# A change to a kernel

A Trainium2 kernel in raw Bass for eight cores. Each change is traced through the code before it is run; then its result is given, and at the end why.

## The inputs

From the reference program:

~~~python
D_MODEL = 2048
BATCH = 4
SEQ = 2048
DEPTH = 1
HEAD_DIM = 64
ATTN_HEADS = D_MODEL // 128
KV_HEADS = ATTN_HEADS // 4
Q_DIM = ATTN_HEADS * HEAD_DIM
KV_DIM = KV_HEADS * HEAD_DIM
WINDOW = 128
ATTN_BLOCK = 128
ROPE_THETA = 10000.0
D_INNER = D_MODEL
SSM_HEAD_DIM = 64
SSM_HEADS = D_INNER // SSM_HEAD_DIM
SSM_GROUPS = 4
D_STATE = 128
CONV_WIDTH = 4
CHUNK = 128
CONV_DIM = D_INNER + 2 * SSM_GROUPS * D_STATE
FFN_HIDDEN = -(-(8 * D_MODEL) // (3 * 256)) * 256
PLE_DIM = 256
IN_DIM = Q_DIM + 2 * KV_DIM + D_INNER + CONV_DIM + SSM_HEADS + 2 * D_MODEL
NORM_EPS = 1e-6
SSM_NORM_EPS = 1e-5
def setup_inputs(seed: int = 0) -> dict:
    key = jax.random.key(seed)
    ks = jax.random.split(key, 24)
    L = DEPTH
    ones_noise = lambda k, shape: 1.0 + 0.05 * jax.random.normal(k, shape, jnp.float32)
    dt0 = jnp.exp(jax.random.uniform(ks[5], (L, SSM_HEADS), jnp.float32, np.log(1e-3), np.log(1e-1)))
    return {
        "x": jax.random.normal(ks[0], (BATCH, SEQ, D_MODEL), jnp.float32),
        "p": jax.random.normal(ks[1], (DEPTH, BATCH, SEQ, PLE_DIM), jnp.float32),
        "positions": jnp.tile(jnp.arange(SEQ, dtype=jnp.int32)[None], (BATCH, 1)),
        "g_mix": ones_noise(ks[2], (L, D_MODEL)),
        "w_in": _dense(ks[3], (L, D_MODEL, IN_DIM), D_MODEL),
        "conv_w": _dense(ks[4], (L, CONV_WIDTH, CONV_DIM), CONV_WIDTH),
        "conv_b": 0.02 * jax.random.normal(ks[6], (L, CONV_DIM), jnp.float32),
        "dt_bias": dt0 + jnp.log(-jnp.expm1(-dt0)),
        "a_log": jnp.log(jax.random.uniform(ks[7], (L, SSM_HEADS), jnp.float32, 1.0, 16.0)),
        "d_skip": ones_noise(ks[8], (L, SSM_HEADS)),
        "g_ssd": ones_noise(ks[9], (L, D_INNER)),
        "sinks": 0.5 * jax.random.normal(ks[10], (L, ATTN_HEADS), jnp.float32),
        "w_attn_br": _dense(ks[11], (L, Q_DIM, D_MODEL), Q_DIM),
        "w_ssd_br": _dense(ks[12], (L, D_INNER, D_MODEL), D_INNER),
        "w_o": _dense(ks[13], (L, D_MODEL, D_MODEL), D_MODEL),
        "g_ffn": ones_noise(ks[14], (L, D_MODEL)),
        "w_gate": _dense(ks[15], (L, D_MODEL, FFN_HIDDEN), D_MODEL),
        "w_up": _dense(ks[16], (L, D_MODEL, FFN_HIDDEN), D_MODEL),
        "w_down": _dense(ks[17], (L, FFN_HIDDEN, D_MODEL), FFN_HIDDEN),
        "g_ple": ones_noise(ks[18], (L, D_MODEL)),
        "w_ple_gate": _dense(ks[19], (L, D_MODEL, D_MODEL), D_MODEL),
        "w_ple_proj": _dense(ks[20], (L, PLE_DIM, D_MODEL), PLE_DIM),
        "g_final": ones_noise(ks[21], (D_MODEL,)),
    }
~~~

## The kernel

This version passes the check below. Parts that the changes do not touch are left out, as marked.

~~~python
import math
import numpy as np
from contextlib import ExitStack
import concourse.bass as bass
import concourse.mybir as mybir
from concourse.bass_utils import run_bass_kernel_spmd
F32 = mybir.dt.float32
BF16 = mybir.dt.bfloat16
I32 = mybir.dt.int32
ALU = mybir.AluOpType
AF = mybir.ActivationFunctionType
AX = mybir.AxisListType
D = 2048
KC = 16
# ... lines 15 to 51 left out
class Banks:
    def __init__(self, banks, full, free):
        self.banks, self.full, self.free = banks, full, free
        self.n = 0
        self.at = {}
        self.given = {k: 0 for k in free}
        self.frees = []
        self.bk = {}
        self.fresh = 0
    def use(self, banks):
        self.banks, self.fresh = banks, self.n
    def claim(self, key, by):
        u = self.n
        self.n += 1
        assert key not in self.at, key
        self.given[by] += 1
        self.at[key] = u
        self.frees.append((by, self.given[by]))
        before = None
        if u - self.fresh >= len(self.banks):
            who, value = self.frees[u - len(self.banks)]
            before = (self.free[who], value)
        self.bk[key] = self.banks[(u - self.fresh) % len(self.banks)]
        return self.bk[key], before
    def bank(self, key):
        return self.bk[key]
    def filled(self, key):
        return self.at[key] + 1
    def freed(self, key):
        return self.frees[self.at[key]][1]
class Count:
    def __init__(self, sem):
        self.sem, self.n = sem, 0
    def up(self, ins):
        ins.then_inc(self.sem, 1)
        self.n += 1
        return self.n
# ... lines 89 to 103 left out
CONV_BLOCKS = [b for g in range(4) for b in (4 * g, 4 * g + 1, 4 * g + 2, 4 * g + 3, 16 + g, 20 + g)]
# ... lines 105 to 116 left out
def build(NT):
    TK = NT * 128
    MW = min(512, TK)
    NG = TK // MW
# ... lines 121 to 143 left out
    with st:
        AW = 53000
        A = Arena(st.enter_context(nc.sbuf_tensor("arena", [128, AW], F32))[:], AW)
        pb = [st.enter_context(nc.psum_tensor("pb%d" % i, [128, 512], F32)) for i in range(8)]
        def sem(name):
            return st.enter_context(nc.semaphore(name))
        cst = A.lo_alloc([128, CST_W], F32)
        def C(name, a=None, b=None):
            o, w = CST[name]
            if a is None:
                return cst[:, o:o + w]
            return cst[:, o + a:o + b]
# ... lines 156 to 163 left out
        UT = A.lo_alloc([128, KC, TK], BF16)
# ... lines 165 to 221 left out
        rstd = A.lo_alloc([128, TK], F32)
# ... lines 223 to 226 left out
        conv_m = conv_buffers()
        HI_C = A.hi
        A.hi = m
        szb = [A.alloc([128, MW], F32) for _ in range(4)]
# ... lines 231 to 278 left out
        s_end = {x: sem("stage_end_" + x) for x in ("pe", "act", "dve", "pool")}
# ... lines 280 to 282 left out
        s_acc_act = sem("acc_free_act")
        s_acc_dve = sem("acc_free_dve")
# ... lines 285 to 303 left out
        s_dve = sem("dve_step")
# ... lines 305 to 313 left out
        s_pt_act = sem("att_probs_t_free")
# ... lines 315 to 321 left out
        s_halo = sem("conv_halo")
        s_conv = sem("conv_done")
        s_silu = sem("conv_silu")
        s_dd = sem("ssd_sums")
        s_ee = sem("ssd_exp")
        s_dd_act = sem("ssd_decay_free")
        s_mb = sem("ssd_tokens")
        s_mb_dve = sem("ssd_tokens_free_dve")
        s_yr = sem("ssd_out")
        s_yr_act = sem("ssd_out_free_act")
        s_yr_dve = sem("ssd_out_free_dve")
        s_tk = sem("ssd_b_copied")
        s_mt = sem("ssd_mt")
# ... lines 335 to 340 stand in the diff
        s_sq = sem("z_square")
        s_mg = sem("merge_done")
        s_h = [sem("h_landed%d" % m) for m in range(KC)]
        s_p = sem("p_landed")
# ... lines 345 to 354 left out
        s_out = sem("out_stored")
        acc = Banks(pb[0:4], s_acc, {"act": s_acc_act, "dve": s_acc_dve})
        aux = Banks(pb[4:7], s_aux, {"act": s_aux_act, "dve": s_aux_dve})
        stb = Banks(pb[7:8], s_st, {"dve": s_st_dve})
# ... lines 359 to 365 stand in the diff
        CH = {}
        LAST = []
        rope_units = {"p": [(b, 0) for b in range(2)],
                      "k": [(b, tg) for b in range(2) for tg in range(NG)],
                      "q": [(hp, tg) for hp in range(8) for tg in range(NG)]}
        ROPE0 = {"p": 0, "k": 2, "q": 2 + 2 * NG}
        conv_p_units = [(blk, tg) for tg in range(NG) for blk in (0, 1)] + [(blk, tg) for blk in CONV_BLOCKS if 2 <= blk < 20 for tg in range(NG)]
        conv_p_blocks = [b for b, tg in conv_p_units if tg == 0]
        conv_m_blocks = CONV_BLOCKS
        conv_m_units = [(blk, tg) for blk in conv_m_blocks for tg in range(NG)]
# ... lines 376 to 391 left out
        CONV0 = {"p": 0, "m": 20}
        zunits = [(fb, tg) for fb in range(12) for tg in range(NG)] + [(fb, tg) for tg in range(NG) for fb in range(12, 16)]
        NX, NZ = len(conv_m_units), len(zunits)
        T0 = 14
        NSQ = 8 * NT
# ... lines 397 to 411 stand in the diff
                 + [u for pc in range(4, 8) for what in ("ga", "ab", "gs", "sb") for u in quarter(what, pc)])
        NQUAD = 4 * NT
        assert MERGE[NQUAD + 4][0] == "ab"
# ... lines 415 to 424 left out
        def barrier(e, me, k):
            e.drain().then_inc(s_end[me], 1)
            all_ended(e, k)
        def all_ended(e, k):
            for x in ("pe", "act", "dve", "pool"):
                e.wait_ge(s_end[x], k)
        with nc.Block() as block:
            @block.tensor
            def _(e):
# ... lines 434 to 447 left out
                def proj(key, by, wb, cb, nk, src, tg):
                    bk = claim(acc, key, by)
                    for k in range(nk):
                        ins = e.matmul(out=bk[:, 0:MW], lhsT=wb[:, k, cb * 128:(cb + 1) * 128],
                                       rhs=(src[k][:, tg * MW:(tg + 1) * MW] if src is MG else src[:, k, tg * MW:(tg + 1) * MW]), start=(k == 0), stop=(k == nk - 1))
                    ins.then_inc(s_acc, 1)
# ... lines 454 to 470 left out
                def xbc(tag, n, units, src):
                    blk, tg = units[n]
# ... lines 473 to 523 left out
                def s1_tokens(s):
                    g, c = s // NT, s % NT
                    cs = slice(c * 128, (c + 1) * 128)
                    if c == 0:
                        e.wait_ge(s_silu, 5 * (g + 1))
                    bk = claim(aux, ("s1", s), "dve")[:].bitcast(BF16)
                    for i in range(4):
                        e.transpose(out=bk[:, i * 128:(i + 1) * 128], in_=XBX_p[g % 2][:, i, cs], identity=identb)
                    e.transpose(out=bk[:, 512:640], in_=XBB_p[:, g % 2, cs], identity=identb).then_inc(s_aux, 1)
                def s1_state(s):
                    g, c = s // NT, s % NT
                    bk = claim(stb, ("s1", g), "dve") if c == 0 else stb.bank(("s1", g))
                    e.wait_ge(s_aux_dve, aux.freed(("s1", s)))
                    e.matmul(out=bk[:, 0:512], lhsT=Btok_p[s % NS1], rhs=xw_p[s % NS1], start=(c == 0), stop=(c == NT - 1)).then_inc(s_s1, 1)
                def gate_proj(i):
                    fb, tg = zunits[i]
# ... lines 540 to 546 stand in the diff
                    g, c, q = ssd_at(u)
                    cs = slice(c * 128, (c + 1) * 128)
                    if c == 0:
                        e.wait_ge(s_silu, CONV0["m"] + 6 * (g + 1))
                    bk = claim(mbb, ("tk", u), "dve")
                    bt = bk[:].bitcast(BF16)
                    for i in range(4):
                        e.transpose(out=bt[:, i * 128:(i + 1) * 128], in_=XBX[:, 4 * g + i, cs], identity=identb)
                    e.transpose(out=bt[:, 512:640], in_=XBB[:, g, cs], identity=identb)
                    e.matmul(out=bk[:, 384:512], lhsT=XBB[:, g, cs], rhs=XBB[:, 4 + g, cs], start=True, stop=True).then_inc(s_mb, 1)
# ... lines 557 to 565 left out
                def ssd_state(u):
# ... lines 567 to 569 left out
                    e.wait_ge(s_mb_dve, mbb.freed(("tk", u)))
                    e.matmul(out=bk[:, 0:512], lhsT=Btok[k % 3], rhs=xw[k % 3], start=True, stop=True).then_inc(s_yr, 1)
                def ssd_out(u):
                    g, c, q = ssd_at(u)
                    cs = slice(c * 128, (c + 1) * 128)
                    bk = claim(yrb, ("y", u), "dve")
                    e.wait_ge(s_mt, u + 1)
                    e.wait_ge(s_mb_dve, mbb.freed(("tk", u - q)))
# ... lines 578 to 583 left out
                    ins.then_inc(s_yr, 1)
# ... lines 585 to 596 left out
                for t in range(TICKS):
# ... lines 598 to 622 left out
                    if t == MN_WIDE:
                        e.wait_ge(s_mrd, 1)
                        for tg in range(NG):
                            bk = claim(aux, ("mrs", tg), "act")
                            for ti in range(TPG):
                                i = tg * TPG + ti
                                ins = e.matmul(out=bk[:, ti * 128:(ti + 1) * 128], lhsT=C("ones"), rhs=rsd[:, i, :], start=True, stop=True)
                            ins.then_inc(s_aux, 1)
                    if t - 3 in S1_TICK:
                        s1_state(S1_TICK[t - 3][0] * NT + S1_TICK[t - 3][1])
                    if t in S1_TICK:
# ... lines 634 to 640 stand in the diff
                    if t < NX:
                        xbc("m", t, conv_m_units, UT)
                    elif t < NX + NZ:
                        gate_proj(t - NX)
                    if t == DTM["cum"]:
                        e.wait_ge(s_dt1, 6)
                        bk = claim(yrb, "cum", "act")
                        for ti in range(NT):
                            e.matmul(out=bk[:, ti * 64:ti * 64 + 32], lhsT=C("tri"), rhs=dtv_m[:, 1, ti, :], start=True, stop=True)
                            ins = e.matmul(out=bk[:, ti * 64 + 32:ti * 64 + 64], lhsT=C("ones"), rhs=dtv_m[:, 1, ti, :], start=True, stop=True)
                        ins.then_inc(s_yr, 1)
                    if 0 <= u - 4 < NSQ:
                        ssd_out(u - 4)
                    if 0 <= u - 3 < NSQ and ssd_at(u - 3)[2] == 0 and ssd_at(u - 3)[1] < NT - 1:
                        ssd_state(u - 3)
                    if 0 <= u < NSQ:
                        if u == 0:
                            e.wait_ge(s_dt1, 7)
# ... lines 659 to 665 stand in the diff
                    e.matmul(out=bk[:, 0:512].rearrange("p (h k) -> p h k", h=2), lhsT=identb, rhs=bc(amaskb[min(j, 1)].unsqueeze(1), [128, 2, 256]), start=True, stop=False)
                    for i in range(2):
                        ins = e.matmul(out=bk[:, i * 256:(i + 1) * 256], lhsT=QT[hh * 64:(hh + 1) * 64, 4 * b + 2 * half + i, j * 128:(j + 1) * 128],
                                       rhs=KT[hh * 64:(hh + 1) * 64, b, j * 128:j * 128 + 256], start=False, stop=(i == 1))
                    ins.then_inc(s_sc, 1)
                def probs_by_key(n):
                    bk = claim(ptb, n, "act")[:].bitcast(BF16)
# ... lines 673 to 677 left out
                def att_out(n):
                    j, b, hh = quads[n]
                    bk = claim(pvb, n, "act")
                    e.wait_ge(s_pt_act, ptb.freed(n))
                    for kb in range(2):
# ... lines 683 to 688 stand in the diff
                                              "gs": ("w_in", OFF_GS, KC, UT, "act"), "sb": ("w_ssd_br", 0, KC, XBX, "dve")}[what]
                    if cb == 0 and tg == 0:
# ... lines 691 to 702 stand in the diff
                        probs_by_key(t - 2)
                    if 0 <= t - 3 < NQUAD:
                        att_out(t - 3)
                    if cb == 1 and tg == NG - 1:
                        end_chunk(ci)
                barrier(e, "pe", 3)
                acc.use(pb[0:6])
                aux.use(pb[6:8])
                for pc in range(8):
                    wo, ci = chunk(("wo", pc), "w_o", 0, KC, pc * 256, (pc + 1) * 256)
                    for cb in range(2):
                        for tg in range(NG):
                            proj(("wo", pc * 2 + cb, tg), "dve", wo, cb, KC, MG, tg)
                    end_chunk(ci)
                def hsum(n, tg):
# ... lines 718 to 722 left out
                    e.matmul(out=bk[:, 0:MW], lhsT=C("ones"), rhs=ssum[:, tg, :], start=True, stop=True).then_inc(s_aux, 1)
                for gi, (ch0, gch) in enumerate(FGROUPS):
# ... lines 725 to 737 left out
                    for cp in range(4):
                        wdn, ci = chunk(("down", gi, cp), "w_down", ch0, ch0 + gch, cp * 512, (cp + 1) * 512)
                        e.wait_ge(s_acc_dve, acc.freed(("up", gi, gch // 2 - 1, 1, NG - 1)))
# ... lines 741 to 749 left out
                for i in range(NU + 2):
                    if i < NU:
                        m, tg = hunits_out[i]
                        pc = m // 2
                        if pc not in wpg and pc < 4:
                            wpg[pc], _ = chunk(("pg", pc), "w_ple_gate", 0, KC, pc * 256, (pc + 1) * 256)
                        elif pc not in wpg:
                            e.wait_ge(s_wx[pc - 4], 16)
# ... lines 758 to 809 left out
            def _(e):
                step = Count(s_act)
# ... lines 812 to 828 left out
                def evac(tag, n, bufs):
                    blk, tg = (conv_p_units if tag == "p" else conv_m_units)[n]
# ... lines 831 to 837 left out
                def silu(tag, blk, bufs):
                    b = CONV0[tag] + (conv_p_blocks if tag == "p" else conv_m_blocks).index(blk)
                    if tag == "m":
                        dst = XBX[:, blk, :] if blk < 16 else XBB[:, blk - 16, :]
                    else:
                        dst = XBX_p[blk // 4 % 2][:, blk % 4, :] if blk < 16 else XBB_p[:, blk % 2, :]
                        if blk >= 18:
                            e.wait_ge(s_aux, aux.filled(("s1", (blk - 18) * NT + NT - 1)))
                        elif blk >= 8 and blk < 16:
                            e.wait_ge(s_aux, aux.filled(("s1", (blk // 4 - 2) * NT + NT - 1)))
                    e.wait_ge(s_conv, b + 1)
                    e.activation(out=dst, in_=bufs[1][b % 2], func=AF.Silu, bias=C("convb", blk, blk + 1)).then_inc(s_silu, 1)
# ... lines 850 to 867 left out
                for t in range(TICKS):
# ... lines 869 to 888 left out
                    elif d[0] == "h":
                        key = ("h", d[1])
                        e.wait_ge(s_acc, acc.filled(key))
                        e.activation(out=halo[:, d[1], 0:3], in_=acc.bank(key)[:, 1:4], func=AF.Copy).then_inc(s_acc_act, 1)
# ... lines 893 to 901 left out
                    if t == DT_TICK + 1:
# ... lines 903 to 905 left out
                        e.activation(out=dtv_p[:, 0, :, :], in_=dtv_p[:, 4, :, :], func=AF.Ln, bias=C("one")).then_inc(s_dt2, 1)
# ... lines 907 to 919 left out
                barrier(e, "act", 1)
                def ssd_copies(u):
# ... lines 922 to 924 left out
                    if k >= 3 and ssd_at(u - 6)[1] < NT - 1:
                        e.wait_ge(s_yr, yrb.filled(("st", u - 6)))
# ... lines 927 to 935 left out
                def ssd_exp_in(u):
# ... lines 937 to 942 left out
                    e.wait_ge(s_ee, u + 1)
                    for i in range(4):
                        o = bk[:, i * 128:(i + 1) * 128]
# ... lines 946 to 952 stand in the diff
                        e.wait_ge(s_sq, i - 3)
# ... lines 954 to 960 stand in the diff
                        e.wait_ge(s_zs, i - 1)
                    e.activation(out=sqb[i % 2], in_=szb[i % 4], func=AF.Square).then_inc(s_sq, 1)
                for t in range(XT):
                    u = t - T0
                    if 0 <= u - 1 < NSQ:
# ... lines 966 to 968 left out
                    if 0 <= u - 2 < NSQ:
                        ssd_exp_in(u - 2)
                    if 0 <= u - 6 < NSQ and ssd_at(u - 6)[2] == 0 and ssd_at(u - 6)[1] < NT - 1:
                        g = ssd_at(u - 6)[0]
                        e.wait_ge(s_yr_dve, yrb.freed(("st", u - 6)))
                        e.wait_ge(s_yr, yrb.filled(("y", u - 5)))
                        e.activation(out=Sbf[:, g, :], in_=S32[:, g, :], func=AF.Copy).then_inc(s_sb, 1)
                    if t - 1 in V_TICK:
# ... lines 977 to 989 stand in the diff
                        e.wait_ge(s_dt2, 5)
                        e.activation(out=dtv_m[:, 0, :, :], in_=dtv_m[:, 7, :, :], func=AF.Ln, bias=C("one")).then_inc(s_dt2, 1)
                    if t == DTM["cs"]:
                        e.wait_ge(s_yr, yrb.filled("cum"))
                        cc = yrb.bank("cum")[:, 0:NT * 64].rearrange("p (t c) -> p t c", t=NT)
                        e.activation(out=dtv_m[:, 4, :, :], in_=cc[:, :, 0:32], func=AF.Copy).then_inc(s_dt2, 1)
                        e.activation(out=dtv_m[:, 3, :, :], in_=cc[:, :, 32:64], func=AF.Copy).then_inc(s_yr_act, 1)
                    if t == DTM["exp"]:
# ... lines 998 to 1002 left out
                barrier(e, "act", 2)
                def exps(n):
# ... lines 1005 to 1008 left out
                    for i in range(4):
                        ins = e.activation(out=sc[n % 2][:, i, :], in_=sct.bank((n, i // 2))[:, i % 2 * 256:(i % 2 + 1) * 256], func=AF.Exp, scale=0.125,
                                           bias=a_[:, 1, i:i + 1], accum_out=a_[:, 2, i:i + 1])
# ... lines 1012 to 1014 left out
                def probs_copy(n):
                    e.wait_ge(s_pt, ptb.filled(n))
                    if n >= 2:
                        e.wait_ge(s_pv, n - 1)
                    e.activation(out=PT[n % 2].rearrange("p h b q -> p (h b q)"), in_=ptb.bank(n)[:].bitcast(BF16), func=AF.Copy).then_inc(s_pt_act, 1)
# ... lines 1020 to 1025 left out
                for t, (what, pc, cb, tg) in enumerate(MERGE):
                    if 0 <= t - 3 < NQUAD:
                        probs_copy(t - 3)
                    if 0 <= t - 4 < NQUAD:
                        att_copy(t - 4)
                    if 0 <= t - 1 < NQUAD:
# ... lines 1032 to 1038 stand in the diff
                        continue
                    if (cb, tg) in taken:
                        e.wait_ge(s_acc_dve, acc.freed(taken[(cb, tg)]))
                    e.wait_ge(s_acc, acc.filled(key))
                    e.activation(out=th[cb * NG + tg], in_=acc.bank(key)[:, 0:MW], func=AF.Tanh, scale=0.5).then_inc(s_acc_act, 1)
                barrier(e, "act", 3)
                def square(n, u, ready):
# ... lines 1046 to 1050 left out
                    e.activation(out=sq[i % 2], in_=H[:, m, tg * MW:(tg + 1) * MW], func=AF.Square, scale=D ** -0.5).then_inc(s_hq, 1)
                def root(n, tgs=range(NG)):
                    for tg in tgs:
                        key = ("hs", n, tg)
                        e.wait_ge(s_aux, aux.filled(key))
                        e.activation(out=rsH[:, tg, :], in_=aux.bank(key)[:, 0:MW], func=AF.Sqrt, bias=C("epsn")).then_inc(s_aux_act, 1)
# ... lines 1057 to 1059 left out
                for gi, (ch0, gch) in enumerate(FGROUPS):
                    for pp in range(gch // 2):
                        if gi == 0 and pp == 0:
                            root(0)
                        for cb in range(2):
                            for tg in range(NG):
                                e.wait_ge(s_gn, i + 1)
                                if i >= 2 * NG:
                                    e.wait_ge(s_acc_dve, acc.freed(("up",) + before + (cb, tg)))
                                e.activation(out=sgf[cb][tg], in_=acc.bank(("gate", gi, pp, cb, tg))[:, 0:MW], func=AF.Silu).then_inc(s_acc_act, 1)
# ... lines 1070 to 1077 left out
                for i in range(NU + 3):
                    if i < NU:
                        e.wait_ge(s_gn, GU + i + 1)
                        if i >= 4:
                            e.wait_ge(s_acc_dve, acc.freed(("pp",) + hunits_out[i - 4]))
                        e.activation(out=sgp[i % 4], in_=acc.bank(("pg",) + hunits_out[i])[:, 0:MW], func=AF.Sigmoid).then_inc(s_acc_act, 1)
                    if i >= 3:
# ... lines 1085 to 1088 left out
                        e.activation(out=sq[(i - 3) % 2], in_=H[:, m, tg * MW:(tg + 1) * MW], func=AF.Square, scale=D ** -0.5).then_inc(s_hq, 1)
# ... lines 1090 to 1093 left out
            def _(e):
                step = Count(s_dve)
                def chain(ins):
                    step.up(ins)
                    e.wait_ge(s_dve, step.n)
                def angles(bufs, cosv, sinv):
# ... lines 1100 to 1105 left out
                    for dst, shift in ((sinv, 0.0), (cosv, math.pi / 2.0)):
# ... lines 1107 to 1115 left out
                        chain(e.tensor_scalar(out=kq, in0=dst, scalar1=-math.pi, scalar2=2.0 * math.pi, op0=ALU.is_lt, op1=ALU.mult))
                        chain(e.tensor_tensor(out=dst, in0=dst, in1=kq, op=ALU.add))
                        e.tensor_scalar(out=dst, in0=dst, scalar1=math.pi, scalar2=-math.pi, op0=ALU.min, op1=ALU.max).then_inc(s_ang, 1)
                def rope(tag, u, dst, cosv, sinv):
# ... lines 1120 to 1124 left out
                    e.tensor_tensor(out=r1[:, 0:ncols], in0=acc.bank(key)[:, 0:ncols], in1=cosv, op=ALU.mult).then_inc(s_acc_dve, 1)
                    e.wait_ge(s_aux, aux.filled(rkey))
                    e.tensor_tensor(out=r2[:, 0:ncols], in0=aux.bank(rkey)[:, 0:ncols], in1=sinv, op=ALU.mult).then_inc(s_aux_dve, 1)
# ... lines 1128 to 1139 stand in the diff
                        e.wait_ge(s_halo, b + 1)
                    if b - 2 >= CONV0[tag]:
                        e.wait_ge(s_silu, b - 1)
                    chain(e.tensor_scalar(out=o, in0=p[:, 0:TK], scalar1=cw(0), scalar2=None, op0=ALU.mult))
                    for j in range(1, 4):
                        ins = e.scalar_tensor_tensor(out=o, in0=p[:, j:j + TK], scalar=cw(j), in1=o, op0=ALU.mult, op1=ALU.add)
                        if j < 3:
                            chain(ins)
                        else:
                            ins.then_inc(s_conv, 1)
                e.wait_ge(s_cst, 16)
                for dst, name in ((identb, "ident"), (rotmb, "rotm"), (trib, "tri"), (amaskb[0], "amask0"), (amaskb[1], "amask")):
                    e.tensor_copy(out=dst, in_=C(name)).then_inc(s_cstb, 1)
                e.tensor_scalar(out=nsink, in0=C("sinks"), scalar1=-1.0, scalar2=None, op0=ALU.mult).then_inc(s_cstb, 1)
# ... lines 1154 to 1157 left out
                for q in range(NQ):
                    e.wait_ge(s_aux_act, aux.freed(("ps", q)))
                    e.reciprocal(out=rsq[q % 2], in_=rsq[q % 2]).then_inc(s_rq, 1)
                    e.wait_ge(s_rq, q + 1)
                    for k in range(KC):
                        ins = e.scalar_tensor_tensor(out=UTp[:, k, q * 256:(q + 1) * 256], in0=(xq + xq2)[q][:, k, :], scalar=C("gmix", k, k + 1), in1=rsq[q % 2], op0=ALU.mult, op1=ALU.mult)
# ... lines 1164 to 1171 left out
                for t in range(TICKS):
# ... lines 1173 to 1185 left out
                    if S1_TICK.get(t - 4, (0, 0))[1] == NT - 1:
                        g = S1_TICK[t - 4][0]
                        e.wait_ge(s_s1, NT * (g + 1))
                        e.tensor_scalar(out=S32[:, g, :], in0=stb.bank(("s1", g))[:, 0:512], scalar1=C("flag"), scalar2=None, op0=ALU.mult).then_inc(s_st_dve, 1)
                    if t in MN_MUL:
                        q, half = MN_MUL[t]
                        e.wait_ge(s_aux_act, aux.freed(("mrs", q * 256 // MW)))
                        e.wait_ge(s_mxg, 2 * q + half + 1)
                        ins = e.tensor_tensor(out=UT[:, 8 * half:8 * half + 8, q * 256:(q + 1) * 256], in0=xq[q % 2][:, 8 * half:8 * half + 8, :],
# ... lines 1195 to 1202 left out
                    if t == DT_TICK + 1:
                        key = ("dt", "p")
                        e.wait_ge(s_acc, acc.filled(key))
                        raw = acc.bank(key)[:, 0:NT * 32].rearrange("p (t h) -> p t h", t=NT)
                        e.tensor_tensor(out=dtv_p[:, 4, :, :], in0=raw, in1=bc(C("dtb").unsqueeze(1), [128, NT, 32]), op=ALU.add).then_inc(s_acc_dve, 1)
                        e.wait_ge(s_acc_dve, acc.freed(key))
# ... lines 1209 to 1212 left out
                    if t == DT_TICK + 5:
                        e.wait_ge(s_dt2, 3)
                        e.wait_ge(s_aux_act, aux.freed(("cum", "p")))
# ... lines 1216 to 1221 left out
                    if t == MN_DIAG:
                        e.wait_ge(s_msq, NT + 1)
                        chain(e.reciprocal(out=rsc[:, 2, :], in_=rsc[:, 1, :]))
                        e.tensor_tensor(out=rsd, in0=bc(C("ident").unsqueeze(1), [128, NT, 128]), in1=bc(rsc[:, 2, :].unsqueeze(2), [128, NT, 128]), op=ALU.mult).then_inc(s_mrd, 1)
                rope_unit(open_rope[1], open_rope[2])
                barrier(e, "dve", 1)
                v = lambda i: dtv_m[:, i, :, :]
                def ssd_by_token(u):
# ... lines 1230 to 1233 left out
                    if k >= 3:
                        e.wait_ge(s_yr, yrb.filled(("y", u - 5)))
                    e.tensor_tensor(out=xd[k % 3].rearrange("p (h d) -> p h d", h=8), in0=src, in1=bc(dtv_m[:, 0, c, 8 * g:8 * g + 8].unsqueeze(2), [128, 8, 64]), op=ALU.mult)
                    e.tensor_tensor(out=xw[k % 3].rearrange("p (h d) -> p h d", h=8), in0=src, in1=bc(dtv_m[:, 6, c, 8 * g:8 * g + 8].unsqueeze(2), [128, 8, 64]), op=ALU.mult)
                    e.tensor_tensor(out=cbm[k % 3], in0=mbb.bank(("tk", u))[:, 384:512], in1=C("tri"), op=ALU.mult).then_inc(s_mb_dve, 1)
                def ssd_mt(u):
                    e.wait_ge(s_dd_act, ddb.freed(u))
                    e.wait_ge(s_mb_dve, kth(u) + 1)
                    if u >= 2:
                        e.wait_ge(s_yr, yrb.filled(("y", u - 2)))
                    e.tensor_tensor(out=MT[u % 2], in0=eD[u % 2], in1=bc(cbm[kth(u) % 3].unsqueeze(1), [128, 4, 128]), op=ALU.mult).then_inc(s_mt, 1)
                def ssd_state_add(u):
                    g, c, q = ssd_at(u)
                    e.wait_ge(s_yr, yrb.filled(("st", u)))
                    e.wait_ge(s_sm, (NT - 1) * g + c + 1)
                    e.tensor_tensor(out=S32[:, g, :], in0=S32[:, g, :], in1=yrb.bank(("st", u))[:, 0:512], op=ALU.add).then_inc(s_yr_dve, 1)
                def ssd_y(u):
                    g, c, q = ssd_at(u)
                    cs = slice(c * 128, (c + 1) * 128)
                    bk = yrb.bank(("y", u))
                    e.wait_ge(s_yr, yrb.filled(("y", u)))
                    e.wait_ge(s_ee, u + 1)
                    chain(e.tensor_tensor(out=yt[u % 2], in0=bk[:, 256:512], in1=eE[u % 6], op=ALU.mult))
                    e.tensor_tensor(out=yt[u % 2], in0=bk[:, 0:256], in1=yt[u % 2], op=ALU.add).then_inc(s_yr_dve, 1)
                    e.wait_ge(s_yr_dve, yrb.freed(("y", u)))
                    for j in range(2):
                        b = 4 * g + 2 * q + j
                        ins = e.scalar_tensor_tensor(out=XBX[:, b, cs], in0=XBX[:, b, cs], scalar=C("dcol", b, b + 1), in1=yt[u % 2][:, j * 128:(j + 1) * 128], op0=ALU.mult, op1=ALU.add)
                    ins.then_inc(s_y, 1)
# ... lines 1263 to 1273 stand in the diff
                        e.wait_ge(s_dt1, 10)
                    if 0 <= u - 1 < NSQ and ssd_at(u - 1)[2] == 0:
                        ssd_by_token(u - 1)
                    if 0 <= u - 3 < NSQ:
                        ssd_mt(u - 3)
                    if 0 <= u - 5 < NSQ:
# ... lines 1280 to 1287 stand in the diff
                        key = ("dt", "m")
                        e.wait_ge(s_acc, acc.filled(key))
                        raw = acc.bank(key)[:, 0:NT * 32].rearrange("p (t h) -> p t h", t=NT)
                        e.tensor_tensor(out=v(7), in0=raw, in1=bc(C("dtb").unsqueeze(1), [128, NT, 32]), op=ALU.add).then_inc(s_acc_dve, 1)
                        e.wait_ge(s_acc_dve, acc.freed(key))
                        e.tensor_scalar(out=v(7), in0=v(7), scalar1=80.0, scalar2=None, op0=ALU.min).then_inc(s_dt1, 1)
                    if t == DTM["a"]:
# ... lines 1295 to 1297 left out
                        chain(e.tensor_copy(out=abf, in_=v(1)))
                        e.tensor_tensor(out=alb, in0=v(1), in1=abf, op=ALU.subtract).then_inc(s_dt1, 1)
                    if t == DTM["sub"]:
                        e.wait_ge(s_dt2, 7)
                        e.wait_ge(s_yr_act, yrb.freed("cum"))
# ... lines 1303 to 1309 left out
                barrier(e, "dve", 2)
                def maxima(n):
# ... lines 1312 to 1319 left out
                    e.tensor_tensor(out=a_[:, 3, :], in0=a_[:, 1, :], in1=C("sinks")[:, 8 * b + hh:8 * b + hh + 7:2], op=ALU.add).then_inc(s_amax, 1)
                def probs(n):
# ... lines 1322 to 1325 left out
                    if n >= 2:
                        e.wait_ge(s_pt, ptb.filled(n - 2))
                    e.tensor_tensor(out=Pn[n % 2], in0=sc[n % 2], in1=bc(a_[:, 5, :].unsqueeze(2), [128, 4, 256]), op=ALU.mult).then_inc(s_apn, 1)
                for t, (what, pc, cb, tg) in enumerate(MERGE):
# ... lines 1330 to 1333 left out
                    if t in (1, 2) and t <= NG:
                        rv = rstd[:, (t - 1) * MW:t * MW]
                        e.wait_ge(s_pt_act, ptb.freed(("ssq", t - 1)))
# ... lines 1337 to 1339 left out
                    if what == "sb":
                        e.wait_ge(s_acc_act, acc.freed(("gs", pc, cb, tg)))
                        chain(e.scalar_tensor_tensor(out=th[slot], in0=th[slot], scalar=1.0, in1=rstd[:, ts], op0=ALU.add, op1=ALU.mult))
                        e.wait_ge(s_acc, acc.filled(key))
                        e.tensor_tensor(out=T2f[:, m, ts] if m < 8 else t2[slot % 2], in0=acc.bank(key)[:, 0:MW], in1=th[slot], op=ALU.mult).then_inc(s_acc_dve, 1)
                        if m >= 8:
                            e.wait_ge(s_acc_dve, acc.freed(key))
                            e.tensor_tensor(out=MG[m][:, ts], in0=t2[slot % 2], in1=t1[slot], op=ALU.add).then_inc(s_mg, 1)
                    elif what == "ab":
                        e.wait_ge(s_acc_act, acc.freed(("ga", pc, cb, tg)))
# ... lines 1350 to 1356 left out
                def add_block(key, m, tg, gname):
                    hv = H[:, m, tg * MW:(tg + 1) * MW]
                    e.wait_ge(s_acc, acc.filled(key))
                    if key[0] == "wo":
                        ins = e.scalar_tensor_tensor(out=hv, in0=acc.bank(key)[:, 0:MW], scalar=0.5, in1=hv, op0=ALU.mult, op1=ALU.add)
                    else:
                        ins = e.tensor_tensor(out=hv, in0=acc.bank(key)[:, 0:MW], in1=hv, op=ALU.add)
# ... lines 1364 to 1445 left out
            def _(e):
# ... lines 1447 to 1462 left out
                def zsum(i):
                    fb, tg = zunits[i]
# ... lines 1465 to 1471 left out
                step = Count(s_pool)
                def chain(ins):
                    step.up(ins)
                    e.wait_ge(s_pool, step.n)
# ... lines 1476 to 1480 left out
                for t in range(TICKS):
                    d = PT_DENSE[t]
                    if d[0] == "x":
                        blk = conv_p_units[d[1]][0]
# ... lines 1485 to 1499 left out
                for t in range(XT):
                    u = t - T0
                    if t < NX:
                        blk, tg = conv_m_units[t]
# ... lines 1504 to 1506 left out
                    elif t < NX + NZ:
                        pc = zunits[t - NX][0] // 2
# ... lines 1509 to 1560 left out
def _pack_cst(inp, hf, NT):
# ... lines 1562 to 1600 left out
    cw = np.asarray(inp["conv_w"][0], np.float32)
# ... lines 1602 to 1619 left out
def make_in_maps(inp, NT):
    x = np.asarray(inp["x"], np.float32)
    B, S, _ = x.shape
    TK = NT * 128
# ... lines 1624 to 1647 left out
def kernel(**inputs):
    x = np.asarray(inputs["x"])
    B, S, _ = x.shape
# ... lines 1651 to 1655 left out
    TK = NT * 128
# ... lines 1657 to 1662 left out
~~~

## The check

Each version is built for the chip and then run in the instruction-level simulator with its race detector on. The run must end, and the outputs must be finite and agree with the reference within bounds. A version can fail by a data race, a semaphore race, a deadlock, NaN or inf, wrong values, a read of memory that it has not written, or a refusal by the build. The simulator fills memory that was never written with NaN and refuses most reads of bytes that still belong to an earlier tile.

## Change 1, to the kernel above

~~~diff
--- before.py
+++ after.py
@@ -335,6 +335,7 @@
         s_y = sem("ssd_y")
         s_sm = sem("ssd_sdecay")
         s_sb = sem("ssd_sbf")
+        s_zt = sem("z_tanh")
         s_vg = sem("z_gained")
         s_zs = sem("z_square_sum")
         s_v = sem("z_gated")
@@ -359,7 +360,7 @@
         sct = Banks(pb[4:7], s_sc, {"act": s_sc_act})
         ddb = Banks(pb[3:5], s_dd, {"act": s_dd_act})
         mbb = Banks(pb[5:6], s_mb, {"dve": s_mb_dve})
-        yrb = Banks(pb[6:8], s_yr, {"act": s_yr_act, "dve": s_yr_dve})
+        yrb = Banks([pb[2], pb[6], pb[7]], s_yr, {"act": s_yr_act, "dve": s_yr_dve})
         ptb = Banks(pb[7:8], s_pt, {"act": s_pt_act})
         pvb = Banks(pb[3:4], s_pv, {"act": s_pv_act})
         PLAN = []
@@ -397,15 +398,15 @@
         ssd_at = lambda u: (u // (2 * NT), u % (2 * NT) // 2, u % 2)
         XT = max(NX + NZ, T0 + NSQ + 6) + 4
         kth = lambda u: u // 2
-        z_tick = lambda i: NX + i // 2 * 2 + 1
+        z_tick = lambda i: NX + i
         def z_ready(i):
             fb, tg = zunits[i]
             u = fb // 4 * 2 * NT + 2 * (tg * TPG + TPG - 1) + fb % 4 // 2
-            return max(z_tick(i) + 1 + i % 2, T0 + u + 6), u
+            return max(z_tick(i) + 1, T0 + u + 6), u
         V_TICK = {}
         for i in range(NZ):
             V_TICK[max(z_ready(i)[0], (max(V_TICK) + 1) if V_TICK else 0)] = i
-        DTM = {"raw": 1, "a": 2, "cum": 4, "cs": 5, "sub": 6, "exp": 7, "mul": 8}
+        DTM = {"raw": 0, "a": 2, "cum": 4, "cs": 5, "sub": 6, "exp": 7, "mul": 8}
         quarter = lambda what, pc: [(what, pc, cb, tg) for cb in range(2) for tg in range(NG)]
         MERGE = ([u for pc in range(4) for what in ("gs", "sb") for u in quarter(what, pc)]
                  + [u for pc in range(4) for what in ("ga", "ab") for u in quarter(what, pc)]
@@ -540,7 +541,7 @@
                     if fb % 2 == 0 and tg == 0:
                         wch[("z", fb // 2)] = chunk(("z", fb // 2), "w_in", 0, KC, OFF_Z + fb * 128, OFF_Z + fb * 128 + 256)
                     w, ci = wch[("z", fb // 2)]
-                    proj(("z", i), "act", w, fb % 2, KC, UT, tg)
+                    proj(("z", i), "dve", w, fb % 2, KC, UT, tg)
                     if fb % 2 == 1 and tg == NG - 1:
                         end_chunk(ci)
                 def ssd_tokens(u):
@@ -634,7 +635,7 @@
                         s1_tokens(S1_TICK[t][0] * NT + S1_TICK[t][1])
                 rot(open_rot[0], open_rot[1], MW)
                 barrier(e, "pe", 1)
-                acc.use(pb[0:3])
+                acc.use(pb[0:2])
                 dtproj("m", UT)
                 for t in range(XT):
                     u = t - T0
@@ -659,7 +660,7 @@
                         if ssd_at(u)[2] == 0:
                             ssd_tokens(u)
                         ssd_decays(u)
-                barrier(e, "pe", 2)
+                e.drain().then_inc(s_end["pe"], 1)
                 def scores(n, half):
                     j, b, hh = quads[n]
                     bk = claim(sct, (n, half), "act")
@@ -683,6 +684,10 @@
                         ins = e.matmul(out=bk[hh * 64:(hh + 1) * 64, 0:512], lhsT=Vt[:, j + kb, (2 * b + hh) * 64:(2 * b + hh + 1) * 64],
                                        rhs=PT[n % 2][:, :, kb, :], start=(kb == 0), stop=(kb == 1))
                     ins.then_inc(s_pv, 1)
+                e.wait_ge(s_acc_dve, acc.freed(("z", NZ - 1)))
+                e.wait_ge(s_dd_act, NSQ)
+                e.wait_ge(s_mb_dve, NSQ // 2)
+                e.wait_ge(s_yr_dve, yrb.freed(("y", NSQ - 1)))
                 acc.use(pb[0:3])
                 for t, (what, pc, cb, tg) in enumerate(MERGE):
                     name, off, nk, src, by = {"ga": ("w_in", OFF_GA, KC, UT, "act"), "ab": ("w_attn_br", 0, 8, attnT, "dve"),
@@ -691,12 +696,15 @@
                         w, ci = chunk((what, pc), name, 0, nk, off + pc * 256, off + (pc + 1) * 256)
                     if t < NQUAD:
                         scores(t, 0)
+                    if what == "sb" and pc == 0 and cb == 0 and tg == 0:
+                        e.wait_ge(s_vg, NZ)
                     if what == "ab" and t == NQUAD + 4:
                         e.wait_ge(s_pv_act, NQUAD)
                     proj((what, pc, cb, tg), by, w, cb, nk, src, tg)
                     if t < NQUAD:
                         scores(t, 1)
                     if t < NG:
+                        e.wait_ge(s_zs, NZ)
                         bk = claim(ptb, ("ssq", t), "act")
                         e.matmul(out=bk[:, 0:MW], lhsT=C("ones"), rhs=rstd[:, t * MW:(t + 1) * MW], start=True, stop=True).then_inc(s_pt, 1)
                     if 0 <= t - 2 < NQUAD:
@@ -946,7 +954,7 @@
                         ins = e.activation(out=o, in_=o, func=AF.Relu, scale=-1.0, bias=dtv_m[:, 2, c, h0 + i:h0 + i + 1])
                     e.wait_ge(s_act, step.up(ins))
                     e.activation(out=eD[u % 2].rearrange("p h l -> p (h l)"), in_=bk[:, 0:512], func=AF.Exp, scale=-1.0).then_inc(s_dd_act, 1)
-                def zsilu(i):
+                def ztanh(i):
                     e.wait_ge(s_acc, acc.filled(("z", i)))
                     if i >= 4:
                         e.wait_ge(s_vg, i - 3)
@@ -954,7 +962,7 @@
                     else:
                         e.wait_ge(s_conv, CONV0["m"] + 24)
                         e.wait_ge(s_silu, CONV0["m"] + 24)
-                    e.activation(out=szb[i % 4], in_=acc.bank(("z", i))[:, 0:MW], func=AF.Silu).then_inc(s_acc_act, 1)
+                    e.activation(out=szb[i % 4], in_=acc.bank(("z", i))[:, 0:MW], func=AF.Tanh, scale=0.5).then_inc(s_zt, 1)
                 def zsquare(i):
                     e.wait_ge(s_v, i + 1)
                     if i >= 2:
@@ -977,13 +985,12 @@
                         zsquare(V_TICK[t - 1])
                     if t < NX:
                         evac("m", t, conv_m)
-                        if conv_m_units[t][1] == 0 and t >= NG:
-                            silu("m", conv_m_units[t - 1][0], conv_m)
-                    elif t == NX:
+                        if conv_m_units[t][1] == 1 and t >= NG:
+                            silu("m", conv_m_units[t - 2][0], conv_m)
+                    if t == NX:
                         silu("m", conv_m_units[NX - 1][0], conv_m)
-                    elif t < NX + NZ and (t - NX) % 2 == 1:
-                        zsilu(t - NX - 1)
-                        zsilu(t - NX)
+                    if NX <= t < NX + NZ:
+                        ztanh(t - NX)
                     if t == DTM["raw"]:
                         e.wait_ge(s_dt1, 5)
                         e.activation(out=dtv_m[:, 7, :, :], in_=dtv_m[:, 7, :, :], func=AF.Exp).then_inc(s_dt2, 1)
@@ -1032,7 +1039,7 @@
                         exps(t - 1)
                     if t < NG:
                         e.wait_ge(s_pt, ptb.filled(("ssq", t)))
-                        e.activation(out=rstd[:, t * MW:(t + 1) * MW], in_=ptb.bank(("ssq", t))[:, 0:MW], func=AF.Sqrt, scale=1.0 / D, bias=C("epss")).then_inc(s_pt_act, 1)
+                        e.activation(out=rstd[:, t * MW:(t + 1) * MW], in_=ptb.bank(("ssq", t))[:, 0:MW], func=AF.Sqrt, scale=0.25 / D, bias=C("epss")).then_inc(s_pt_act, 1)
                     key = (what, pc, cb, tg)
                     if what in ("ab", "sb"):
                         taken[(cb, tg)] = key
@@ -1128,12 +1135,35 @@
                     e.wait_ge(s_acc_dve, acc.freed(key))
                     e.wait_ge(s_aux_dve, aux.freed(rkey))
                     e.tensor_tensor(out=dst, in0=r1[:, 0:ncols], in1=r2[:, 0:ncols], op=ALU.add).then_inc(s_rope, 1)
+                def conv_half(n, p, o):
+                    blk, tg = conv_m_units[n]
+                    b = CONV0["m"] + conv_m_blocks.index(blk)
+                    cw = lambda j: C("convw", blk * 4 + j, blk * 4 + j + 1)
+                    e.wait_ge(s_acc_act, acc.freed(("xbc", "m", n)))
+                    e.wait_ge(s_halo, b + 1)
+                    if b - 2 >= CONV0["m"]:
+                        e.wait_ge(s_silu, b - 1)
+                    chain(e.tensor_scalar(out=o, in0=p[:, 0:TK], scalar1=cw(0), scalar2=None, op0=ALU.mult))
+                    step.up(e.scalar_tensor_tensor(out=o, in0=p[:, 1:1 + TK], scalar=cw(1), in1=o, op0=ALU.mult, op1=ALU.add))
+                def conv_rest(n):
+                    blk, tg = conv_m_units[n]
+                    if tg < NG - 1:
+                        return
+                    b = CONV0["m"] + conv_m_blocks.index(blk)
+                    p, o = conv_m[0][b % 2], conv_m[1][b % 2]
+                    cw = lambda j: C("convw", blk * 4 + j, blk * 4 + j + 1)
+                    e.wait_ge(s_dve, step.n)
+                    chain(e.scalar_tensor_tensor(out=o, in0=p[:, 2:2 + TK], scalar=cw(2), in1=o, op0=ALU.mult, op1=ALU.add))
+                    e.scalar_tensor_tensor(out=o, in0=p[:, 3:3 + TK], scalar=cw(3), in1=o, op0=ALU.mult, op1=ALU.add).then_inc(s_conv, 1)
                 def conv(tag, n, bufs):
                     blk, tg = (conv_p_units if tag == "p" else conv_m_units)[n]
                     if tg < NG - 1:
                         return
                     b = CONV0[tag] + (conv_p_blocks if tag == "p" else conv_m_blocks).index(blk)
                     p, o = bufs[0][b % 2], bufs[1][b % 2]
+                    if tag == "m":
+                        conv_half(n, p, o)
+                        return
                     cw = lambda j: C("convw", blk * 4 + j, blk * 4 + j + 1)
                     e.wait_ge(s_acc_act, acc.freed(("xbc", tag, n)))
                     if tag == "m":
@@ -1263,11 +1293,14 @@
                 def zgate(i):
                     fb, tg = zunits[i]
                     yv = XBX[:, fb, tg * MW:(tg + 1) * MW]
-                    e.wait_ge(s_acc_act, acc.freed(("z", i)))
+                    e.wait_ge(s_acc_dve, acc.freed(("z", i)))
                     e.wait_ge(s_y, z_ready(i)[1] + 1)
                     e.tensor_tensor(out=szb[i % 4], in0=yv, in1=szb[i % 4], op=ALU.mult).then_inc(s_v, 1)
                     e.wait_ge(s_v, i + 1)
-                    e.tensor_scalar(out=yv, in0=szb[i % 4], scalar1=C("gssd", fb, fb + 1), scalar2=None, op0=ALU.mult).then_inc(s_vg, 1)
+                    e.tensor_scalar(out=yv, in0=szb[i % 4], scalar1=C("gssd", fb, fb + 1), scalar2=0.5, op0=ALU.mult, op1=ALU.mult).then_inc(s_vg, 1)
+                def zsilu2(i):
+                    e.wait_ge(s_zt, i + 1)
+                    e.scalar_tensor_tensor(out=szb[i % 4], in0=szb[i % 4], scalar=1.0, in1=acc.bank(("z", i))[:, 0:MW], op0=ALU.add, op1=ALU.mult).then_inc(s_acc_dve, 1)
                 for t in range(XT):
                     u = t - T0
                     if u == 1:
@@ -1280,8 +1313,12 @@
                         if ssd_at(u - 5)[2] == 0 and ssd_at(u - 5)[1] < NT - 1:
                             ssd_state_add(u - 5)
                         ssd_y(u - 5)
+                    if 0 <= t - 1 - NX < NZ:
+                        zsilu2(t - 1 - NX)
                     if t in V_TICK:
                         zgate(V_TICK[t])
+                    if 1 <= t <= NX:
+                        conv_rest(t - 1)
                     if t < NX:
                         conv("m", t, conv_m)
                     if t == DTM["raw"]:
~~~

### Trace

1. Hunks in order.
   - New semaphore `s_zt`.
   - `yrb` goes from banks 6, 7 to banks 2, 6, 7.
   - `z_tick` becomes `NX + i`, and `DTM["raw"]` goes from 1 to 0.
   - `("z", i)` is now freed by "dve".
   - `acc.use(pb[0:2])` for the SSD phase.
   - PE's barrier 2 becomes a bare drain with an increment. Waits are added before the merge, before the first `sb`, and before `ssq`.
   - ACT: `ztanh` replaces `zsilu`, `silu` runs later, and the Sqrt scale is 0.25/D.
   - DVE: conv splits into `conv_half` and `conv_rest`, a new `zsilu2` is added, and `zgate` gains a factor of 0.5.

2. Sizes. Four sequences of 2048 tokens over eight cores fit 1024 tokens per core: NT = 8, TK = 1024, MW = 512, NG = 2, TPG = 4. So NX = 48, NZ = 32, T0 = 14, NSQ = 64, and XT = max(80, 84) + 4 = 88.

3. `acc` on two banks. `dtproj` takes bank 0, xbc 0 bank 1, and xbc 1 bank 0 after dt is freed. Would DVE block before freeing dt? At t=0 `conv("m", 0)` has tg = 0 and returns, so raw runs at tick 0 and frees the bank. With raw at tick 1, `conv` for unit 1 would have waited on that very xbc 1. ACT's raw at tick 0 follows `evac` 0 and needs only DVE's raw. This start does not lock.

4. Silu schedule. ACT at odd t from 3 runs `silu(units[t-2])`: t=3 gives local block 0, t=13 block 5, t=47 block 22. At t=48 it runs block 23. All 24 run, in order. PE's `ssd_tokens` at u=0 (t=14) needs six silus; the sixth is at ACT tick 13, whose conv ends at DVE tick 12. For g=1, t=30 needs block 11, done at ACT tick 25.

5. Split conv. `conv_half` for local block m sits at DVE tick 2m+1 and `conv_rest` at 2m+2. The second multiply is `step.up(...)` without a wait. Can `conv_rest` read `o` early? It starts with `e.wait_ge(s_dve, step.n)`, and step.n is at or past that increment, so the same-engine read-after-write that the Trainium skill's Vector engine page says needs a semaphore has one. Overwriting `o` is guarded by `s_silu, b - 1`, that is block m-2, done at ACT tick 2m-1. Reading `p` is guarded by `s_acc_act` and `s_halo`, both kept. The evac line guarding `p` is left out; block m-2's conv ends at DVE tick 2m-2, before ACT tick 2m.

6. Last conv. ACT tick 48 needs `conv_rest(47)`, in DVE tick 48. Does DVE tick 48 need something later on ACT? It runs `ssd_by_token(33)` (ACT copies of 33 come at the head of ACT tick 48) and `ssd_mt(31)` (ACT `ssd_exp_in(31)` at tick 47). Both precede the silu on ACT, so there is no cycle.

7. z path. `ztanh(i)` at ACT tick 48+i waits for s_acc, writes szb[i%4] and raises `s_zt`. `zsilu2(i)` at DVE tick 49+i waits for `s_zt, i + 1`, then reads PSUM. It has no s_acc wait, but ACT's own wait on the fill precedes the s_zt increment. ACT's read has ended too, so the two readers do not collide in the bank. The operands are one PSUM and one SBUF tensor, which the PSUM page allows. PE claims z i at tick 48+i after z i-2 is freed at DVE tick 47+i. That tick's SSD work needs PE tick 46+i at most and ACT copies at the head of tick 47+i.

8. szb reuse and V_TICK. z_ready is max(49+i, 20+u). V(i) = 49+i to i=23 (u=46 at i=17 gives 66 = 49+17). Then i=24..27 sit at 74, 75, 76, 77 and i=28..31 at 82, 83, 84, 85. `ztanh(28)` at tick 76 waits `s_vg` 25 (zgate 24, DVE 74) and `s_sq` 25 (zsquare 24, ACT 75). `ztanh(31)` at 79 needs zgate 27 at 77 and zsquare 27 at 78. All come earlier. The last gate is at 85 and its square at 86, below XT = 88. The first four wait for `s_conv` 44 and `s_silu` 44 before overwriting the conv buffers.

9. Arithmetic. Tanh(z/2)+1 times z is 2·silu(z). `zgate` stores twice y·silu in szb, and XBX gets g·0.5 of it, the old value. The square sum is fourfold and the Sqrt uses 0.25/D, with eps unscaled. Values agree. `zgate`'s scalars are one pointer and one immediate.

10. `yrb` with three banks. Claims run cum, st0, y0, y1, st2, y2, y3. DVE frees st0, y0, y1, st2, the same order, so counts match. y1 waits for cum on `s_yr_act`. Did two-bank pressure guard an SBUF buffer? MT has `s_yr` of y(u-2), xd has y(u-5), and Sbf has y(u-5) and st. The eE guard is in left-out lines. Bank 2 is outside `acc`'s two, and barrier 1 closes its earlier use.

11. Removed barrier on PE. PSUM first: banks 0, 1 are covered by z 31 freed (earlier xbc evacuations are implied by claims). Banks 3, 4 are covered by `s_dd_act, NSQ`; bank 5 by `s_mb_dve` 32, one per even u; banks 2, 6, 7 by y 63, the last DVE free. ACT's copy of B tokens frees through DVE's count; its wait is left out. So sct, ptb, pvb and acc start on released banks.

12. SBUF reads by PE. `gs` reads UT, unchanged since phase 1; scores read QT, KT and the masks. `sb` reads XBX after `s_vg, NZ`, raised by the last write of each z unit. `ssq` reads rstd after `s_zs, NZ`. Later reads of PT and attnT have their own counts. Could PE's waits lock? `s_zs` and `s_vg` come from work before the other engines' barrier 2, which needs only PE's drain increment, already issued. PE's s_end total is then 2, so barrier 3 still counts right.

13. Counters. s_acc_act no longer counts z on either side; s_acc_dve counts dt, then z 0..31 in claim order. Merge weights may now move earlier; their loading lines are left out, and only PSUM is written by PE itself.

14. Weighing. No printed line yields a race, a cycle or a value change. The riskiest new access is PE's merge matmuls into banks 0-7 without the barrier; `e.wait_ge(s_yr_dve, yrb.freed(("y", NSQ - 1)))` with its three neighbours closes it, and `s_vg`/`s_zs` close the XBX and rstd reads. What remains is the unseen weight ring and guards. The forecast is a pass.

Verdict before the run: it passes the check (chance of passing: 79 in 100).

### Result

The version passed the check. It also gave the right result on a Trainium2 chip.

## Why change 1 passed

A near version deadlocked:

~~~text
DeadlockException: Deadlock detected!
simulate(): machine quiescent with 5 timeline(s) still parked — deadlock:
  Core 0: PE waits for DVE, DVE waits for ACT, ACT waits for PE.
  Core 0: PE is stuck at I-2126 (EventSemaphore, just before kernel.py:452): acc_free_dve (Sem117) is 23 and must be >= 24. DVE I-17522 (TensorTensor, kernel.py:1328) would add 1, but comes 6 instructions after I-17516, where DVE is stuck; 440 more instructions would add to it.
[cut]
~~~

From that version to this one:

~~~diff
--- before.py
+++ after.py
@@ -407,5 +407,5 @@
         for i in range(NZ):
             V_TICK[max(z_ready(i)[0], (max(V_TICK) + 1) if V_TICK else 0)] = i
-        DTM = {"raw": 1, "a": 2, "cum": 4, "cs": 5, "sub": 6, "exp": 7, "mul": 8}
+        DTM = {"raw": 0, "a": 2, "cum": 4, "cs": 5, "sub": 6, "exp": 7, "mul": 8}
         quarter = lambda what, pc: [(what, pc, cb, tg) for cb in range(2) for tg in range(NG)]
         MERGE = ([u for pc in range(4) for what in ("gs", "sb") for u in quarter(what, pc)]
~~~

The change most easily breaks at the start of the SSD loop. After `acc.use(pb[0:2])`, `dtproj("m", UT)` takes bank 0, xbc unit 0 bank 1, and xbc unit 1 needs bank 0 again, so `claim` makes PE wait until DVE frees dt. DVE frees dt in the `DTM["raw"]` block, which stands after `conv("m", t, conv_m)` in the tick. With `"raw": 0`, that conv call returns at once (tg 0), so dt is freed before any wait on xbc unit 1.

The near version keeps `"raw": 1`. There DVE first enters `conv_half` for unit 1 and waits for ACT's evacuation, ACT waits for PE to fill unit 1, and PE waits for dt. The message fits: phase one gives 22 rope frees and one dt free, so `acc_free_dve` is 23, and dt would be the 24th. Counting from the first wait in `conv_half`, the dt TensorTensor comes six instructions later, as reported. The count, together with "DVE waits for ACT", places DVE at this wait, though the message does not print the instruction.

Three banks protected the kernel before the change: unit 1 then took bank 2, without waiting for dt. The rule comes from the code: a bank must be freed before its consumer waits for the bank's next fill.

The trace in hindsight. The forecast was right. Step 3 decided it: it placed dt, xbc 0 and xbc 1 on the two banks and saw that with raw at tick 1 the earlier `conv` call would wait on "that very xbc 1", the cycle the near version's message shows.

Step 6 is false in "It runs `ssd_by_token(33)`". `ssd_at(33)[2]` is 1, so that call is skipped at tick 48. The conclusion of no cycle stands.

Step 14 named the merge matmuls as the riskiest access; the near run points at the dt bank instead. Steps 5, 11 and 13 left the evac guard, the ACT token copy and the weight loading to left-out lines; the pass settles those doubts for the simulator, and the chip gave the right result.

To carry over. When a bank ring shrinks, recount which earlier claim each new claim waits for, and check that its consumer frees that bank before it waits for data from the new claim.
